# A change to a kernel

A Trainium2 kernel in Tile. Each change is traced through the code before it is run; then its result is given, and at the end why.

## The inputs

From the reference program:

~~~python
D_MODEL = 1024
BATCH = 1
SEQ = 256
DEPTH = 1
ATT_HEADS = 8
ATT_HEAD_DIM = 128
ATT_WIDTH = ATT_HEADS * ATT_HEAD_DIM
MOBA_BLOCK = 256
MOBA_TOPK = 3
Q_CHUNK = 128
ROPE_THETA = 500000.0
ROPE_DIM = ATT_HEAD_DIM // 4
GDN_HEADS = 8
GDN_KDIM = 128
GDN_VDIM = 128
GDN_KWIDTH = GDN_HEADS * GDN_KDIM
GDN_VWIDTH = GDN_HEADS * GDN_VDIM
CONV_WIDTH = 4
GDN_CHUNK = 64
EPS = 1e-6
NEG = -1e30
IN_SPLITS = [ATT_WIDTH, ATT_WIDTH, ATT_WIDTH, ATT_WIDTH,
             GDN_KWIDTH, GDN_KWIDTH, GDN_VWIDTH, GDN_VWIDTH,
             GDN_HEADS, GDN_HEADS,
             D_MODEL, D_MODEL]
IN_COLS = int(sum(IN_SPLITS))
IN_OFFSETS = [int(o) for o in np.cumsum(IN_SPLITS)[:-1]]
PLE_DIM = 256
MLA_HEADS = 8
MLA_NOPE_DIM = 64
MLA_ROPE_DIM = 32
MLA_V_DIM = 64
Q_LORA_RANK = 384
KV_LORA_RANK = 256
SB_HEADS = 8
SB_HEAD_DIM = 64
MLA_WIDTH = MLA_HEADS * MLA_V_DIM
SB_WIDTH = SB_HEADS * SB_HEAD_DIM
MIX_WIDTH = MLA_WIDTH + SB_WIDTH
ROPE_THETA_2 = 10000.0
Q_BLOCK = 128
def setup_inputs(seed=0):
    out = dict(first_inputs(seed))
    for name, value in second_inputs(seed + 1).items():
        if name != "x":
            out[name + "_2"] = value
    return out
def setup_inputs(seed=0):
    import zlib
    import numpy as np
    out = dict(_drawn_inputs(seed))
    spreads = {}
    factors = {'b_router_2': 2.797, 'b_gu_2': 8.0, 'b_dn_2': 8.0, 'g_ple_2': 22.497}
    for name, (base, spread) in spreads.items():
        noise = np.random.default_rng([zlib.crc32(name.encode()), seed]).standard_normal(out[name].shape)
        drawn = base * np.exp(spread * noise) if base else spread * noise
        out[name] = __import__('jax').numpy.asarray(drawn.astype(out[name].dtype))
    for name, factor in factors.items():
        out[name] = (out[name] * factor).astype(out[name].dtype)
    return out
~~~

## The kernel

This version passes the check below. Parts that the changes do not touch are left out, as marked.

~~~python
from contextlib import ExitStack
import concourse.bass as bass
import concourse.tile as tile
from concourse import mybir
from concourse._compat import with_exitstack
F32 = mybir.dt.float32
F32R = mybir.dt.float32r
I32 = mybir.dt.int32
U32 = mybir.dt.uint32
AF = mybir.ActivationFunctionType
ALU = mybir.AluOpType
AX = mybir.AxisListType
P = 128
S = 256
D = 1024
NEG = -1e30
EPS = 1e-6
LEVELS = (2, 4, 8, 16, 32, 64)
def _consts():
    import numpy as np
    r = np.arange(P)[:, None]
    c = np.arange(P)[None, :]
# ... lines 23 to 52 left out
_CARR, _COFF = _consts()
@with_exitstack
def tile_net(ctx: ExitStack, tc: tile.TileContext, a: dict, dbg=None):
    nc = tc.nc
    V, A, G, T, SY = nc.vector, nc.scalar, nc.gpsimd, nc.tensor, nc.sync
    dbg = dbg or {}
    cst = ctx.enter_context(tc.tile_pool(name="cst", bufs=1))
    st = ctx.enter_context(tc.tile_pool(name="st", bufs=1))
    sm = ctx.enter_context(tc.tile_pool(name="sm", bufs=4))
    hres = cst.tile([P, 2, D], F32, name="hres")
# ... lines 63 to 65 left out
    ctab = [cst.tile([P, cuts[i + 1] - cuts[i]], F32, name=f"C{i}") for i in range(2)]
    SY.dma_start(ctab[0], a["const"][:, :cuts[1]])
    def cc(k):
        o, n = _COFF[k]
        i = max(i for i in range(3) if cuts[i] <= o)
        return ctab[i][:, o - cuts[i]:o - cuts[i] + n]
    ident = cc("ident")
    RAW, HL = 3, 2
# ... lines 74 to 76 left out
    def slots():
        return sum(n_ for _, _, n_ in raws)
    def load(src, kc, n, pool=None, rows="(k p) n -> p k n"):
# ... lines 80 to 88 left out
        raw = pool.tile([P, 2048], F32, name=name, bufs=nb)
        SY.dma_start(raw[:, :kc * n].rearrange("p (k n) -> p k n", k=kc), src.rearrange(rows, p=P))
        return raw
    def piece(src, kc, n, raw=None, by=None):
        if raw is None:
            raw = load(src, kc, n)
        i = count[1] % sum(n_ for _, n_ in parts)
        count[1] += 1
        pool, nb = parts[0] if i < parts[0][1] else parts[1]
        hi = pool.tile([P, 2048], F32R, name="whi", bufs=nb)
        lo = pool.tile([P, 2048], F32R, name="wlo", bufs=nb)
        m = kc * n
        split(hi[:, :m], lo[:, :m], raw[:, :m], by)
        v = lambda t: t[:, :m].rearrange("p (k n) -> p k n", k=kc)
        return v(hi), v(lo)
    def rows_piece(W, i, pool=None):
        nh, k0 = i // 2, (i % 2) * 4
        return load(W[k0 * P:(k0 + 4) * P, nh * 512:(nh + 1) * 512], 4, 512, pool)
    def proj_rows(pp, w, W, xh, xl, evac, raw=(), wide=2, name="pm"):
        pcs = []
        for i in range(4):
# ... lines 110 to 113 left out
            else:
                pcs.append([])
                for q in range(2):
                    h_ = w.tile([P, 2, 512], F32R, name="w4")
                    l_ = w.tile([P, 2, 512], F32R, name="w4")
                    split(h_, l_, r_[:, q * 1024:(q + 1) * 1024].rearrange("p (k n) -> p k n", k=2))
                    pcs[-1] += [(h_[:, k], l_[:, k]) for k in range(2)]
        for t in range(2):
            ts = slice(t * P, (t + 1) * P)
            for nh in range(2):
                ps = pp.tile([P, 512], F32, name=name)
# ... lines 125 to 130 left out
    def proj_tok_g(pp, w, xh, xl, nk, n, evac, raw=None):
        ps = [pp.tile([P, 512], F32, name="pm") for _ in range(2)]
# ... lines 133 to 147 left out
    def proj_tok_first(pp, w, xh, xl, n, evac, between, raw=(None, None)):
        step = 2048 // n
        pcs = [piece(w[k0 * P:min(k0 + step, 8) * P], min(step, 8 - k0), n, raw[k0 // step]) for k0 in (0, step)]
        for t in range(2):
            ts = slice(t * P, (t + 1) * P)
            ps = pp.tile([P, 512], F32, name="pm")
# ... lines 154 to 161 left out
    def proj_T_g(pp, w, xh, xl, nk, evac, raw=None):
        ps = [pp.tile([P, 512], F32, name="pm") for _ in range(2)]
# ... lines 164 to 179 left out
    def drain(g):
        for _ in g:
            pass
    def proj_tok(*x):
        drain(proj_tok_g(*x))
    def proj_T(*x):
        drain(proj_T_g(*x))
# ... lines 187 to 206 left out
    class Pool:
        def __init__(self, pool, **bufs):
            self.pool, self.bufs = pool, bufs
        def tile(self, shape, dt, name):
            return self.pool.tile(shape, dt, name=name, bufs=self.bufs[name])
    class Pair:
        def __init__(self, w):
            self.t = [w.tile([P, 4, S], F32R, name="w4") for _ in range(2)]
        def __getitem__(self, key):
            _, c, sl = key if len(key) == 3 else (*key, slice(None))
            return self.t[c // 4][:, c % 4, sl]
        def part(self, c0, n, sl=slice(None)):
            assert c0 // 4 == (c0 + n - 1) // 4
            return self.t[c0 // 4][:, c0 % 4:c0 % 4 + n, sl]
    class Room:
        def __init__(self):
            t = st.tile([P, 2048], F32R, name="raw", bufs=RAW)
            self.t = t.rearrange("p (c s) -> p c s", c=8)
        def __getitem__(self, key):
            return self.t[key]
        def part(self, c0, n, sl=slice(None)):
            return self.t[:, c0:c0 + n, sl]
    class View:
        def __init__(self, pair, c0):
            self.p, self.c0 = pair, c0
        def __getitem__(self, key):
            return self.p[(key[0], key[1] + self.c0) + tuple(key[2:])]
    def rsqrt(ss, n, scale, eps, name):
        t = sm.tile([P, 16], F32, name="rs_t")
        r = sm.tile([P, 16], F32, name=name)
        V.tensor_scalar(t[:, :n], ss, scale, eps, ALU.mult, ALU.add)
        G.tensor_tensor(r[:, :n], t[:, :n], cc("nhalf")[:, :n], ALU.pow)
        return r
    def transpose(out, in_):
        k = in_.shape[0]
        T.transpose(out, in_, ident[:k, :k])
    def bc(ap, n):
        return ap[:, :, None].broadcast_to([ap.shape[0], ap.shape[1], n])
    def bm(ap, n):
        return ap[:, None, :].broadcast_to([ap.shape[0], n, ap.shape[1]])
    def split(hi, lo, src, by=None):
        A.copy(hi, src)
        (by or V).tensor_tensor(lo, src, hi.bitcast(F32), ALU.subtract)
    vT = cst.tile([P, 8 + P], F32, name="vT")
    voff = {"pre_norm_w": 0}
    v0 = cst.tile([8, P], F32, name="vrow0")
    SY.dma_start(v0, a["pre_norm_w"].rearrange("o (c p) -> (o c) p", p=P))
    SY.dma_start(hres[:, 1], xsrc[:, 1])
    def vec(n, i=0):
        return vT[:, voff[n] + i:voff[n] + i + 1]
    def vecs(n, i, k):
        return vT[:, voff[n] + i:voff[n] + i + k]
    def norm_T(wk, pm, x, gname, xh, xl, tiles=(0, 1)):
        us = {}
        for t in tiles:
            ss = sm.tile([P, 1], F32, name="n_ss")
            u = us[t] = wk.tile([P, D], F32, name="w4")
# ... lines 264 to 266 left out
        for t in tiles:
            for b in range(2):
                ps = pm.tile([P, 4, P], F32, name="pm")
                for j in range(4):
                    transpose(ps[:, j], us[t][:, (4 * b + j) * P:(4 * b + j + 1) * P])
                uT = wk.tile([P, 4, P], F32, name="w2")
# ... lines 273 to 275 left out
    def softmax_T(wk, pm, heads, qT, kT, scale, normalise, res):
        rsum = sm.tile([P, 2, 4], F32, name="sf_r")
        p1 = wk.tile([P, 4, 256], F32, name="w4")
        p0 = wk.tile([P, 4, 256], F32, name="w4")
        for t in range(2):
# ... lines 281 to 283 left out
            ssum = sm.tile([P, 4], F32, name="sf_s")
            mx = sm.tile([P, 4], F32, name="sf_m")
            for b in range(t + 1):
                ps = pm.tile([P, per, kn], F32, name="pm")
# ... lines 288 to 301 left out
        PT = []
        dst = [wk.tile([P, 4, P], F32, name="w2") for _ in range(3)]
        for i, (pr, k0) in enumerate(((p0, 0), (p1, 0), (p1, P))):
            ps = pm.tile([P, 4, P], F32, name="pm")
# ... lines 306 to 311 left out
    def rope(wk, dst, src, cos2, sin2, nh):
        t1 = wk.pool.tile([P, 8, 32], F32, name="rp1", bufs=2)[:, :nh]
        t2 = wk.pool.tile([P, 8, 32], F32, name="rp2", bufs=2)[:, :nh]
        V.tensor_tensor(t1, src, bm(cos2, nh), ALU.mult)
        V.tensor_tensor(t2[:, :, 0:16], src[:, :, 16:32], bm(sin2[:, 0:16], nh), ALU.mult)
        V.tensor_tensor(t2[:, :, 16:32], src[:, :, 0:16], bm(sin2[:, 16:32], nh), ALU.mult)
        V.tensor_tensor(dst, t1, t2, ALU.add)
    keep = Pool(ctx.enter_context(tc.tile_pool(name="keep", bufs=1)), w4=4)
    ORDER = "01kstvo"
    cp = ctx.enter_context(ExitStack())
    pp = cp.enter_context(tc.tile_pool(name="pp", bufs=4, space=bass.MemoryType.PSUM))
    with ExitStack() as c1:
        wk = c1.enter_context(tc.tile_pool(name="wk", bufs=1))
        pm = c1.enter_context(tc.tile_pool(name="ps", bufs=4, space=bass.MemoryType.PSUM))
        NB = {"w4": 18, "w2": 16, "w1": 4}
# ... lines 327 to 329 left out
        ps = pm.tile([P, P], F32, name="pm")
# ... lines 331 to 335 left out
        ctab.append(wk.tile([P, cuts[3] - cuts[2]], F32, name="C2"))
# ... lines 337 to 342 left out
        vr = wk.tile([P, P], F32, name="vrow1")
# ... lines 344 to 350 left out
        ps = pm.tile([P, P], F32, name="pm")
        transpose(ps[:, :at], vr[:at])
        V.tensor_copy(vT[:, 8:8 + at], ps[:, :at])
        gdnw = wk.tile([P, 1], F32, name="gdnw")
        V.tensor_scalar(gdnw, vec("gdn_norm_w"), 0.5, None, ALU.mult)
        cos2 = wk.tile([P, 2, 2, 16], F32, name="cos2")
        sin2 = wk.tile([P, 2, 2, 16], F32, name="sin2")
        c2f = cos2.rearrange("p t a b -> p t (a b)")
        s2f = sin2.rearrange("p t a b -> p t (a b)")
        def angles():
            posi = sm.tile([P, 2], I32, name="posi", bufs=1)
            SY.dma_start(posi, a["positions_2"].rearrange("o (t p) -> p (o t)", p=P))
            posf = sm.tile([P, 2], F32, name="posf", bufs=1)
            V.tensor_copy(posf, posi)
            ang = sm.tile([P, 2, 16], F32, name="ang", bufs=1)
            kk = sm.tile([P, 2, 16], F32, name="angk", bufs=1)
            V.tensor_tensor(ang, bc(posf, 16), bm(cc("inv2"), 2), ALU.mult)
            MAGIC = 12582912.0
            TWO_PI = 6.283185307179586
# ... lines 370 to 372 left out
            PI = 3.1415925
# ... lines 374 to 386 left out
        alog = wk.tile([P, 8], F32, name="alog")
        dtb = wk.tile([P, 8], F32, name="dtb")
        SY.dma_start(alog, a["a_log"].broadcast_to([P, 8]))
        SY.dma_start(dtb, a["dt_bias"].broadcast_to([P, 8]))
        bet = wk.tile([P, 2, 8], F32, name="bet")
        gg = wk.tile([P, 2, 8], F32, name="gg")
        expG = wk.tile([P, 2, 8], F32, name="expG")
        nexpG = wk.tile([P, 8], F32, name="nexpG")
        kdf = wk.tile([P, 8], F32, name="kdf")
        hbet = wk.tile([P, 2, 8], F32, name="hbet")
        def decays():
            hi, lo = piece(w_in[:, 8192:8208], 8, 16)
            ps = pp.tile([16, 256], F32, name="pm")
# ... lines 400 to 404 left out
            bt = w.tile([P, 256], F32, name="w1")
            A.copy(bt[:16], ps)
            yield 1.0
            ps = pm.tile([P, 2, 16], F32, name="pm")
# ... lines 409 to 414 left out
            ea = sm.tile([P, 8], F32, name="ea")
            A.activation(ea, alog, AF.Exp)
            sp = sm.tile([P, 2, 8], F32, name="sp")
# ... lines 418 to 423 left out
            ps = pm.tile([P, 4, 8], F32, name="pm")
# ... lines 425 to 427 left out
            Gc = sm.tile([P, 8], F32, name="Gc")
# ... lines 429 to 434 left out
        def conv_half(hh, res):
            for i in range(3):
                cv = w.tile([P, 4, S], F32, name="w4")
                def ev(b, ps, i=i, cv=cv):
                    xpad = wk.tile([P, 2, 260], F32, name="xpad", bufs=2)
# ... lines 440 to 449 left out
                    th = w.tile([P, 2, S], F32, name="w2")
# ... lines 451 to 459 left out
        def four(f):
            ps = pm.tile([P, 4, P], F32, name="pm")
            for j in range(4):
                f(j, ps[:, j])
            return ps
        def heads4(l, r):
            return four(lambda j, o: T.matmul(o, l(j), r(j), start=True, stop=True))
        def gdn_half(hh, cq, ck, cv):
            hs = slice(hh * 4, hh * 4 + 4)
            KQ = [w.tile([P, 4, 2, P], F32, name="w4") for _ in range(2)]
            KT = w.tile([P, 4, S], F32, name="w4")
            vb = w.tile([P, 2, 4, P], F32, name="w4")
            kdec = w.tile([P, 4, P], F32, name="w2")
            MT, QK, TT, Ts = [], [], [], []
            for t in range(2):
                ts = slice(t * P, (t + 1) * P)
                dm = w.tile([P, 4, P], F32, name="w2")
                gl = w.tile([P, 4, P], F32, name="w2")
# ... lines 478 to 484 left out
                for nm, src, sc in (("q", cq, P ** -0.5), ("k", ck, None)):
                    dst = tk[nm] = w.tile([P, 4, P], F32, name="w2")
                    ps = four(lambda j, o: transpose(o, src[:, j, ts]))
                    sq = w.tile([P, 4, P], F32, name="w2")
                    A.activation(sq, ps, AF.Square)
                    ss = sm.tile([P, 4], F32, name="l_ss")
# ... lines 491 to 496 left out
                kb = w.tile([P, 4, P], F32, name="w2")
# ... lines 498 to 507 left out
                mq = w.tile([P, 4, 2, P], F32, name="w4")
                for b in range(2):
                    ps = pm.tile([P, 2, 2, P], F32, name="pm")
# ... lines 511 to 516 left out
                tt = w.tile([P, 4, P], F32, name="w2")
# ... lines 518 to 521 left out
                tn = w.tile([P, 4, P], F32, name="w2")
# ... lines 523 to 526 left out
            for li, s in enumerate(LEVELS):
                ev = [Ts[t].rearrange("p h (b o s) -> p h b o s", o=2, s=s)[:, :, :, 0] for t in range(2)]
                ys, pss = [], []
                for t in range(2):
                    ps = pm.tile([P, 4, 64], F32, name="pm")
                    for j in range(4):
                        T.matmul(ps[:, j], MT[t][:, j], ev[t][:, j], start=True, stop=True)
                    y = w.tile([P, 4, 64], F32, name="w1")
# ... lines 535 to 537 left out
                if s == 64:
                    for t in range(2):
                        ps = pm.tile([P, 4, 64], F32, name="pm")
# ... lines 541 to 544 left out
                for t in range(2):
                    ps = pm.tile([P, 4, 64], F32, name="pm")
# ... lines 547 to 550 left out
                for t in range(2):
                    ps = four(lambda j, o: transpose(o, Ts[t][:, j]))
                    tt = w.tile([P, 4, P], F32, name="w2")
# ... lines 554 to 556 left out
            vn = [w.tile([P, 4, P], F32, name="w2") for _ in range(2)]
            st_ = w.tile([P, 4, P], F32, name="w2")
# ... lines 559 to 564 left out
            o = w.tile([P, 2, 4, P], F32, name="w4")
# ... lines 566 to 568 left out
            R = w.tile([P, 4, P], F32, name="w2")
# ... lines 570 to 581 left out
            oT = w.tile([P, 4, S], F32, name="w4")
            oTb[hh] = oT
            for t in range(2):
                sq = w.tile([P, 4, P], F32, name="w2")
                A.activation(sq, o[:, t], AF.Square)
                ss = sm.tile([P, 4], F32, name="l_ss")
# ... lines 588 to 595 left out
        def attn_proj(hh, tok):
            for i, nm in enumerate("qkv"):
                z = w.tile([P, 2, 4, P], F32, name="w4")
                def ev(t, ps, z=z, nm=nm):
                    p3 = ps.rearrange("p (h d) -> p h d", h=4)
                    A.copy(z[:, t], p3)
                    if nm != "v":
                        rope(w, z[:, t, :, 0:32], p3[:, :, 0:32], cc("cosa")[:, t * 32:t * 32 + 32],
                             cc("sina")[:, t * 32:t * 32 + 32], 4)
                base = i * 1024 + hh * 512
                yield from proj_tok_g(pp, w_in[:, base:base + 512], xh, xl, 8, 512, ev)
                tok[nm] = z
        def attn_half(hh, tok):
            qk = {}
            for nm in "qk":
                d = w.tile([P, 4, S], F32, name="w4")
# ... lines 612 to 618 left out
            PT, _ = res[0]
            oT = w.tile([P, 4, S], F32, name="w4")
# ... lines 621 to 625 left out
            ps = pm.tile([P, 4, P], F32, name="pm")
# ... lines 627 to 631 left out
        def z_half(base, hh, res):
            sz = w.tile([P, 4, S], F32, name="w4")
            def ev(b, ps):
                th = w.tile([P, 2, S], F32, name="w2")
                A.activation(th, ps, AF.Tanh, scale=0.5)
                V.scalar_tensor_tensor(sz[:, 2 * b:2 * b + 2], th, 1.0, ps, ALU.add, ALU.mult)
            yield from proj_T_g(pp, w_in[:, base + hh * 512:base + hh * 512 + 512], xh, xl, 8, ev)
            res.append(sz)
        def gate_half(br, hh, res):
            gt = w.tile([P, 4, S], F32, name="w4")
            def ev(b, ps):
                A.activation(gt[:, 2 * b:2 * b + 2], ps, AF.Tanh, scale=0.5)
            base = 8208 + br * 1024 + hh * 512
            yield from proj_T_g(pp, w_in[:, base:base + 512], xh, xl, 8, ev)
            res.append(gt)
# ... lines 647 to 669 left out
        mg = [w.tile([P, 4, S], F32, name="w4") for _ in range(2)]
# ... lines 671 to 676 left out
                def ev(b, ps, br=br, hh=hh):
                    g = gates[br * 2 + hh][:, 2 * b:2 * b + 2]
                    m = mg[hh][:, 2 * b:2 * b + 2]
                    if br == 0:
                        V.scalar_tensor_tensor(m, g, 1.0, ps, ALU.add, ALU.mult)
                    else:
                        V.scalar_tensor_tensor(g, g, 1.0, ps, ALU.add, ALU.mult)
                        V.tensor_tensor(m, m, g, ALU.add)
# ... lines 685 to 691 left out
        pnw = w.tile([P, D], F32, name="w4")
        SY.dma_start(pnw, a["post_norm_w"].broadcast_to([P, D]))
        oo = [w.tile([P, D], F32, name="w4") for _ in range(2)]
        ssq = sm.tile([P, 2, 2], F32, name="po_ss")
        def ev(t, nh, ps):
            o = oo[t][:, nh * 512:nh * 512 + 512]
            A.copy(o, ps)
            j = w.tile([P, 512], F32, name="w2")
# ... lines 700 to 702 left out
            s1 = sm.tile([P, 1], F32, name="po_s1")
# ... lines 704 to 716 left out
        cq = w.tile([P, 2, 384], F32, name="w4")
        ckv = w.tile([P, 2, 288], F32, name="w4")
        kr = sm.tile([P, 2, 1, 32], F32, name="kr", bufs=1)
        lh = Pair(w)
        ll = Pair(w)
        qtok = [w.tile([P, 8, 96], F32, name="w4") for _ in range(2)]
        ktok = [w.tile([P, 8, 96], F32, name="w4") for _ in range(2)]
        vm = w.tile([P, 2, 8, 64], F32, name="w4")
        om = w.tile([P, 2, 8, 64], F32, name="w4")
        osb = w.tile([P, 2, 8, 64], F32, name="w4")
        def latent(src, n, c0_, gname):
            for t in range(2):
# ... lines 729 to 732 left out
                sq = w.tile([P, 512], F32, name="w2")
                ss = sm.tile([P, 1], F32, name="n_ss")
# ... lines 735 to 739 left out
                ps = pm.tile([P, 4, P], F32, name="pm")
                for j in range(m):
                    transpose(ps[:, j], sq[:, j * P:(j + 1) * P])
                uT = w.tile([P, 4, P], F32, name="w2")
# ... lines 744 to 746 left out
        def lora(g):
            def ev(t, ps):
                p3 = ps.rearrange("p (h d) -> p h d", h=4)
                q3 = qtok[t][:, 4 * g:4 * g + 4]
                A.copy(q3[:, :, 0:64], p3[:, :, 0:64])
                rope(w, q3[:, :, 64:96], p3[:, :, 64:96], c2f[:, t], s2f[:, t], 4)
            yield from proj_tok_g(pp, a["w_uq_2"][0][:, g * 384:(g + 1) * 384], lh, ll, 3, 384, ev)
            def ev2(t, ps):
                p3 = ps.rearrange("p (h d) -> p h d", h=4)
                A.copy(ktok[t][:, 4 * g:4 * g + 4, 0:64], p3[:, :, 0:64])
                A.copy(vm[:, t, 4 * g:4 * g + 4], p3[:, :, 64:128])
            yield from proj_tok_g(pp, a["w_ukv_2"][0][:, g * 512:(g + 1) * 512], View(lh, 4), View(ll, 4), 2, 512, ev2)
        def mla(g):
            qT = w.tile([P, 4, S], F32, name="w4")
            kT = w.tile([P, 4, S], F32, name="w4")
            for src, dst in ((qtok, qT), (ktok, kT)):
                for t in range(2):
                    ps = pm.tile([P, 4, P], F32, name="pm")
# ... lines 765 to 771 left out
            for t in range(2):
                ps = pm.tile([P, 4, 64], F32, name="pm")
# ... lines 774 to 779 left out
        SC = 64 ** -0.5
        uneg = w.tile([P, P], F32, name="w1")
        def stick(g, qsT, ksT):
            sp0 = w.tile([P, 4, S], F32, name="w4")
            sp1 = w.tile([P, 4, P], F32, name="w2")
            ls0 = w.tile([P, 4, S], F32, name="w4")
            ls1 = w.tile([P, 4, P], F32, name="w2")
            zs = []
            for par in range(2):
                rs = slice(64 * par, 64 * par + 64)
                hs = slice(2 * par, 2 * par + 2)
                z0 = pm.tile([P, 2, S], F32, name="pm")
                z1 = pm.tile([P, 2, P], F32, name="pm")
# ... lines 793 to 798 left out
                for z, sp, ls in ((z0, sp0[:, hs], ls0[:, hs]), (z1, sp1[:, hs], ls1[:, hs])):
# ... lines 800 to 802 left out
                    zz = w.tile([P, 2, S], F32, name="w2")[:, :, :z.shape[2]]
# ... lines 804 to 812 left out
            for b in range(2):
                ps = pm.tile([P, 2, S], F32, name="pm")
# ... lines 815 to 819 left out
            ps = pm.tile([P, 4, P], F32, name="pm")
# ... lines 821 to 827 left out
            for t in range(2):
                ps = pm.tile([P, 4, 64], F32, name="pm")
# ... lines 830 to 838 left out
        def out_T(src, t, c0_, gname):
            ts = slice(t * P, (t + 1) * P)
            sf = src[:, t].rearrange("p h d -> p (h d)")
            sq = w.tile([P, 512], F32, name="w2")
            ss = sm.tile([P, 1], F32, name="n_ss")
# ... lines 844 to 846 left out
            ps = pm.tile([P, 4, P], F32, name="pm")
            for j in range(4):
                transpose(ps[:, j], sq[:, j * P:(j + 1) * P])
            uT = w.tile([P, 4, P], F32, name="w2")
# ... lines 851 to 853 left out
        def out_part(t, nh, hi, lo, c0_):
            ts = slice(t * P, (t + 1) * P)
            mh, ml = turned
            ps = acc[2 * t + nh]
            for k in range(4):
                T.matmul(ps, mh[:, c0_ + k, ts], hi[:, k], start=c0_ + k == 0, stop=False)
                T.matmul(ps, mh[:, c0_ + k, ts], lo[:, k], start=False, stop=False)
                T.matmul(ps, ml[:, c0_ + k, ts], hi[:, k], start=False, stop=c0_ + k == 7)
        def out_first():
            while len(ready) < 2:
                yield 0.0
            turned.extend(Pair(keep) for _ in range(2))
            for t in range(2):
                out_T(om, t, 0, "g_out_mla_2")
                yield 0.0
            pcs.extend(piece(None, 4, 512, w_) for w_ in wo[:2])
            acc.extend(pp.tile([P, 512], F32, name="pm") for _ in range(4))
            for t in range(2):
                out_part(t, 0, *pcs[0], 0)
                yield 0.0
        def fill2():
# ... lines 875 to 880 left out
            qsT = w.tile([P, 4, S], F32, name="w4")
            ksT = w.tile([P, 4, S], F32, name="w4")
            yield from proj_T_g(pp, w_in2[:, 672:1184], xh, xl, 8, lambda b, ps: A.activation(qsT[:, 2 * b:2 * b + 2], ps, AF.Copy, scale=SC))
            for c_ in ORDER:
# ... lines 885 to 892 left out
                elif c_ == "v":
                    v_ = w.tile([P, 2, 512], F32, name="w4")
# ... lines 895 to 912 left out
    raw2 = ctx.enter_context(tc.tile_pool(name="raw2", bufs=1))
    raws += [(raw2, "raw", RAW2), (raw2, "whi", 2), (raw2, "wlo", 2), (st, "whi", HL), (st, "wlo", HL)]
    parts.append((raw2, 2))
    NE = 32
    NJ = 15
    wgu = a["w_gu_2"].rearrange("o e d f -> (o e d) f")
    wdn = a["w_dn_2"].rearrange("o e d f -> (o e d) f")
    def pieces(units):
        for i in range(len(units) + 1):
            if i < len(units):
                rs = [p["row"]() for p in units[i]["places"]]
                for k in range(8):
                    for r in rs:
                        yield wgu[bass.ds(r + k * P, P)], 1, 2 * D, "(k p) n -> p k n"
            if i:
                rs = [p["row"]() for p in units[i - 1]["places"]]
                for q in range(4):
                    for r in rs:
                        yield wdn[bass.ds(r + q * 2 * P, 2 * P)], 2, D, "(p k) n -> p k n"
    def ahead_or_none(order):
        for src, kc, m, rows in order:
            return load(src, kc, m, None, rows), kc, m
    def ahead(order, n, pool=None):
        return [(load(src, kc, m, pool, rows), kc, m) for src, kc, m, rows in (next(order) for _ in range(n))]
    def in_register(ap):
        r = []
        def row():
            if not r:
                r.append(nc.values_load(ap, engines=[mybir.EngineType.SP], min_val=0, max_val=NE - 1) * D)
            return r[0]
        return row
    with ExitStack() as c3:
        kp = c3.enter_context(tc.tile_pool(name="kp", bufs=1))
        vm_ = kp.tile([P, 2, NE], F32, name="vm_")
        gate = kp.tile([P, 2, NE], F32, name="gate")
        sel = kp.tile([P, 2, NE], F32, name="sel")
        selp = kp.tile([P, 2, NE], F32, name="selp")
        ov = kp.tile([P, NE], F32, name="ov")
        st0 = kp.tile([P, NE], F32, name="st0")
        ce = kp.tile([P, NE], F32, name="ce")
        cnt = kp.tile([P, NE], F32, name="cnt")
        vo = kp.tile([P, 2], F32, name="vo")
        eidi = kp.tile([P, NE], I32, name="eidi")
        vp = kp.tile([P, 2, NE], F32, name="vp")
        gp = kp.tile([P, 2, NE], F32, name="gp")
        o0 = kp.tile([P, NE], F32, name="o0")
        novi = kp.tile([P, 1], I32, name="novi")
        bguT = kp.tile([P, NE, 16], F32, name="bguT")
        lgs = [kp.tile([P, NE], F32, name="lg", bufs=2) for _ in range(2)]
        m8 = [kp.tile([P, 8], F32, name="m8", bufs=2) for _ in range(2)]
# ... lines 963 to 965 left out
        DBL, NS = 15, 3
        def place(i):
            col = lambda x, y: lambda t: (x if i < NS else y)[:, t, i:i + 1]
            bias = lambda: bguT[:, i]
            v = [col(vm_, vp)] + [lambda t: vo[:, t:t + 1]] * (i == DBL)
            return dict(v=v, g=col(gate, gp), bias=lambda: bguT[:, i],
                        row=(lambda: i * D) if i < NS else in_register(eidi[0:1, i:i + 1]))
        def unit(ps_, i):
            return dict(places=ps_, at=i)
        def kind(b):
            return "pair" if len(b["places"]) == 2 else "double" if len(b["places"][0]["v"]) == 2 else "single"
        def rows_of(b):
            return [(v, p["g"]) for p in b["places"] for v in p["v"]]
        with ExitStack() as c4:
            wk = c4.enter_context(tc.tile_pool(name="wk3", bufs=1))
            pm = c4.enter_context(tc.tile_pool(name="pm3", bufs=4, space=bass.MemoryType.PSUM))
            gmo = wk.tile([P, D], F32, name="gmo")
            SY.dma_start(gmo, a["g_moe_2"].broadcast_to([P, D]))
            brt = wk.tile([P, NE], F32, name="brt")
            SY.dma_start(brt, a["b_router_2"].broadcast_to([P, NE]))
            wr = wk.tile([P, 8, NE], F32, name="wr")
            SY.dma_start(wr, a["w_router_2"][0].rearrange("(k p) e -> p k e", p=P))
            sums = wk.tile([P, 2, P], F32, name="sums")
            SY.dma_start(sums, a["const"][:, cuts[2]:cuts[2] + 2 * P].rearrange("p (a b) -> p a b", a=2))
            ones, ustr = sums[:, 0], sums[:, 1]
            brs = [wk.tile([P, 2 * P], F32, name="br", bufs=2) for _ in range(2)]
            for g in range(2):
                SY.dma_start(brs[g], a["b_gu_2"][0].rearrange("e (q f) -> (e q) f", f=2 * P)[g * P:(g + 1) * P])
            places = [place(i) for i in range(NE)]
            units = [unit(places[:1], 0)]
            for i in range(1, NE):
                if len(units[-1]["places"]) == 1 and len(units) > 1 and DBL not in (i, i - 1):
                    units[-1]["places"].append(places[i])
                else:
                    units.append(unit([places[i]], i))
            order = pieces(units)
            ready = ahead(order, RAW + RAW2 + 4)
            rr, ut = [], []
            us = [wk.tile([P, D], F32, name="u", bufs=2) for _ in range(2)]
            uTs = [wk.tile([P, 8, P], F32, name="uT", bufs=2) for _ in range(2)]
            ssq = sm.tile([P, 2, 2], F32, name="po_ss")
            def turn(t, b):
                hs = slice(b * 512, b * 512 + 512)
                V.tensor_tensor(us[t][:, hs], hres[:, t, hs], gmo[:, hs], ALU.mult)
                ps = pm.tile([P, 4, P], F32, name="pm")
# ... lines 1011 to 1013 left out
                sq = wk.tile([P, 512], F32, name="sq")
                A.activation(sq, hres[:, t, hs], AF.Square, accum_out=ssq[:, t, b:b + 1])
                if b:
                    s1 = sm.tile([P, 1], F32, name="po_s1")
                    V.tensor_tensor(s1, ssq[:, t, 0:1], ssq[:, t, 1:2], ALU.add)
                    rr.append(rsqrt(s1, 1, 1.0 / D, EPS, "n_r"))
            def choose(t):
                lg = lgs[t]
                ps = pm.tile([P, NE], F32, name="pm")
# ... lines 1023 to 1025 left out
                i8 = wk.tile([P, 8], U32, name="i8", bufs=2)
                f8 = wk.tile([P, 8], F32, name="f8", bufs=2)
# ... lines 1028 to 1033 left out
            for g in range(2):
                ps = pm.tile([P, 2, P], F32, name="pm")
# ... lines 1036 to 1054 left out
            ps = pm.tile([P, 3, NE], F32, name="pm")
# ... lines 1056 to 1063 left out
            for t in range(2):
                ut.append(keep.tile([P, D], F32, name="w4"))
                A.activation(ut[t], us[t], AF.Copy, scale=rr[t][:, :1])
        def gates():
            for t in range(2):
                nm = kp.tile([P, 1], F32, name="nm", bufs=2)
                lg = lgs[t]
                V.tensor_scalar(nm, m8[t][:, 0:1], -1.0, None, ALU.mult)
                A.activation(lg, lg, AF.Exp, bias=nm)
                V.tensor_tensor(lg, lg, sel[:, t], ALU.mult)
                sg = kp.tile([P, 1], F32, name="sg", bufs=2)
                V.tensor_reduce(sg, lg, AX.X, ALU.add)
                V.reciprocal(sg, sg)
                V.tensor_scalar(gate[:, t], lg, sg, None, ALU.mult)
            yield
        n0 = kp.tile([P, NE], F32, name="n0")
        def chosen():
            most, mi, mf = kp.tile([P, 8], F32, name="most"), kp.tile([P, 8], U32, name="mi"), kp.tile([P, 1], F32, name="mf")
            x = kp.tile([P, NE], F32, name="x")
# ... lines 1083 to 1094 left out
        def changes():
            V.tensor_scalar(n0, o0, -1.0, 1.0, ALU.mult, ALU.add)
            for src, dst, own in ((vm_, vp, vo), (gate, gp, None)):
                x2 = kp.tile([P, 2, NE], F32, name="x2")
                V.tensor_tensor(x2, src, bm(o0, 2), ALU.mult)
                e = kp.tile([P, 2], F32, name="e", bufs=2)
# ... lines 1101 to 1108 left out
            x3 = wk.tile([P, NE, 16], F32, name="sw", bufs=4)
            V.tensor_tensor(x3, bguT, bc(o0, 16), ALU.mult)
            e = kp.tile([P, 16], F32, name="e16")
            V.tensor_reduce(e, x3.rearrange("p e c -> p c e"), AX.X, ALU.add)
            V.tensor_tensor(x3, bc(o0, 16), bm(bguT[:, DBL], NE), ALU.mult)
            V.tensor_tensor(bguT, bguT, bc(n0, 16), ALU.mult)
            V.tensor_tensor(bguT, bguT, x3, ALU.add)
            V.tensor_copy(bguT[:, DBL], e)
            yield
        def overflow():
            V.tensor_scalar(ov, cnt, 64.0, None, ALU.is_gt)
            V.tensor_tensor(st0, ov, o0, ALU.mult)
            V.scalar_tensor_tensor(ov, cnt, 128.0, ov, ALU.is_gt, ALU.add)
            V.scalar_tensor_tensor(ov, cnt, 192.0, ov, ALU.is_gt, ALU.add)
            V.tensor_tensor(ov, ov, st0, ALU.subtract)
            cs = [ce, kp.tile([P, NE], F32, name="cs")]
            V.tensor_copy(cs[1], ov)
            for i in range(5):
                s_, d_ = cs[(i + 1) % 2], cs[i % 2]
                n = 1 << i
                V.tensor_copy(d_[:, :n], s_[:, :n])
                V.tensor_tensor(d_[:, n:], s_[:, n:], s_[:, :NE - n], ALU.add)
            yield
            V.tensor_copy(novi, ce[:, NE - 1:NE])
            V.tensor_tensor(st0, ce, ov, ALU.subtract)
            yield
        cp.close()
        wk = c3.enter_context(tc.tile_pool(name="wk4", bufs=1))
        ph = c3.enter_context(tc.tile_pool(name="ph", bufs=4, space=bass.MemoryType.PSUM))
        pm = c3.enter_context(tc.tile_pool(name="pm4", bufs=4, space=bass.MemoryType.PSUM))
        def mm(*x_, **y_):
            return tc.keep_in_program_order(T.matmul(*x_, **y_))
        def turn_(out, in_):
            k = in_.shape[0]
            return tc.keep_in_program_order(T.transpose(out, in_, ident[:k, :k]))
        def gather(b):
            vs = [v for v, _ in rows_of(b)]
            nb = len(vs)
            dd = wk.tile([P, 2, 2, 64], F32, name="dd", bufs=1)
            for t in range(2):
                for i in range(nb):
                    V.tensor_scalar(dd[:, t, i], iota, vs[i](t), None, ALU.is_equal)
            b["xs"] = wk.tile([P, 8, P], F32, name="xs", bufs=2)
            n = nb * 64
            yield
            for z in range(2):
                ps = pm.tile([P, 4, P], F32, name="pm")
                for c_ in range(4):
                    ds_ = slice((4 * z + c_) * P, (4 * z + c_ + 1) * P)
                    for t in range(2):
                        mm(ps[:, c_, :n], ut[t][:, ds_], dd[:, t, :nb], start=t == 0, stop=t == 1)
                A.copy(b["xs"][:, 4 * z:4 * z + 4, :n], ps[:, :, :n])
                yield
        def scatter_rows(b):
            dg = wk.tile([P, 2, 2, 64], F32, name="dg", bufs=1)
            rs = rows_of(b)
            for t in range(2):
                for i, (v, g) in enumerate(rs):
                    n = 3 - len(rs)
                    V.tensor_scalar(dg[:, t, i:i + n], bm(iota, n), v(t), g(t), ALU.is_equal, ALU.mult)
            yield
            ps = pm.tile([P, 2, P], F32, name="pm")
            for t in range(2):
                turn_(ps[:, t], dg[:, t].rearrange("p a s -> p (a s)"))
            b["oh"] = wk.tile([P, 2, P], F32R, name="ohT", bufs=3)
            b["gs"] = wk.tile([P, 1], F32, name="gs", bufs=3)
            V.tensor_scalar(b["oh"], ps, 0.0, None, ALU.is_gt)
            V.tensor_reduce(b["gs"], ps.rearrange("p t k -> p (t k)"), AX.X, ALU.add)
            yield
        def activation(b, z):
            kd = kind(b)
            n = 1 if kd == "single" else 2
            m = 8 // n
            if z < n:
                gl = []
                for i in range(2):
                    ps = pm.tile([P, m, 64 * n], F32, name="pm")
                    for c_ in range(m):
                        q, k = (z * m + c_) // 2, c_ % 2
                        h = b["hs"][i][:, q * 2 * P + k:(q + 1) * 2 * P:2]
                        if n == 1:
                            mm(ps[:, c_], h, cc("fold"), start=True, stop=True)
                        else:
                            turn_(ps[:, c_], h)
                    gl.append(ps)
                for i in range(2):
                    ps = gl[i]
                    g = gl[i] = wk.tile([P, m, 64 * n], F32, name="sw", bufs=4)
                    cs = slice(i * 8 + z * m, i * 8 + z * m + m)
                    if kd == "pair":
                        bi = bguT[:, b["at"]:b["at"] + 2, cs].rearrange("p e c -> p c e")
                        bi = bi[:, :, :, None].broadcast_to([P, m, 2, 64])
                        V.tensor_tensor(g.rearrange("p c (e s) -> p c e s", e=2), ps.rearrange("p c (e s) -> p c e s", e=2), bi, ALU.add)
                    else:
                        V.tensor_tensor(g, ps, bc(b["places"][0]["bias"]()[:, cs], 64 * n), ALU.add)
                    if i:
                        V.tensor_scalar(g, g, 7.0, -7.0, ALU.min, ALU.max)
                    else:
                        V.tensor_scalar(g, g, 7.0, None, ALU.min)
                        A.activation(g, g, AF.Silu, scale=1.702)
                g, l = gl
                V.scalar_tensor_tensor(g, l, 1.0, g, ALU.add, ALU.mult)
                act = wk.tile([P, m, 64 * n], F32, name="act", bufs=4)
                A.activation(act, g, AF.Copy, scale=1 / 1.702)
                b["act"].append(act)
                yield
        def gated(b, yp, room):
            b["y"] = yh, yl = [wk.tile([P, D], F32R, name=nm, bufs=nb) for nm, nb in (room or (("yh", 1), ("yl", 1)))]
            for n_ in range(2):
                ns = slice(n_ * 512, n_ * 512 + 512)
                A.activation(yh[:, ns], yp[n_], AF.Copy, scale=b["gs"])
                V.scalar_tensor_tensor(yl[:, ns], yp[n_], b["gs"], yh[:, ns].bitcast(F32), ALU.mult, ALU.subtract)
        def combine(b, tiles=(0, 1)):
            for t in tiles:
                pss = [pm.tile([P, 512], F32, name="pm") for _ in range(2)]
                for nh in range(2):
                    ns = slice(nh * 512, nh * 512 + 512)
                    for i, y in enumerate(b["y"]):
                        mm(pss[nh], b["oh"][:, t], y[:, ns], start=i == 0, stop=i == 1)
                for nh in range(2):
                    o = hres[:, t, nh * 512:nh * 512 + 512]
                    V.tensor_tensor(o, o, pss[nh], ALU.add)
                yield
        def bias_of(ev):
            br = wk.tile([P, 512], F32, name="sw", bufs=4)[:8, :2 * P]
            SY.dma_start(br, a["b_gu_2"][0].rearrange("e (q f) -> e q f", f=2 * P)[bass.ds(ev, 1)].rearrange("o q f -> (o q) f"))
            ps = pm.tile([P, 2, 8], F32, name="pm")
            for k in range(2):
                turn_(ps[:, k], br[:, k::2])
            bi = wk.tile([P, 16], F32, name="bie")
            V.tensor_copy(bi.rearrange("p (q k) -> p k q", k=2), ps)
            return bi
        def run(units, order, ready, more=None, room=None):
            more = more or {}
            n = len(units)
            held = []
            def refill():
                while len(ready) < slots() - 1 - len(held):
                    r = ahead_or_none(order)
                    if r is None:
                        return
                    ready.append(r)
            def nxt():
                if not ready:
                    ready.extend(ahead(order, 1))
                raw, kc, m = ready.pop(0)
                return raw[:, :kc * m].rearrange("p (k n) -> p k n", k=kc)
            def products(kd, outs, chunk, x, ws, z, nchunks, js=(0, 1)):
                for j in js:
                    o = outs[j]
                    sl = slice(j * 512, j * 512 + 512)
                    if kd == "double":
                        mm(o, x(None, chunk), ws[0][:, z, sl], start=chunk == 0, stop=chunk == nchunks - 1)
                        continue
                    for i in range(2):
                        if kd == "pair":
                            c_, w_, zz = chunk, ws[i], z
                            first, last = c_ == 0, c_ == nchunks - 1
                        else:
                            c_ = chunk + i
                            w_, zz = (ws[i], z) if len(ws) == 2 else (ws[0], z + i)
                            first, last = c_ < 2, c_ >= nchunks - 2
                        mm(o[64 * i:64 * i + 64], x(i, c_), w_[:, zz, sl], start=first, stop=last)
            todo = []
            def start(g):
                next(g, None)
                todo.append(g)
            def flush():
                for g in todo:
                    drain(g)
                todo.clear()
            def after(i):
                todo.extend(f(held) for f in more.get(i, ()))
            drain(gather(units[0]))
            after(-1)
            if n > 1:
                start(gather(units[1]))
            flush()
            done = []
            for i in range(n + 1):
                if i < n:
                    b = units[i]
                    kd = kind(b)
                    xs = b["xs"]
                    x = lambda h, c_: xs[:, c_] if h is None else xs[:, c_, 64 * h:64 * h + 64] if kd == "pair" else xs[:, c_, :64]
                    hp = [ph.tile([P, 512], F32, name="ph") for _ in range(4)]
                    k = 0
                    while k < 8:
                        ws = [nxt() for _ in range(1 if kd == "double" else 2)]
                        products(kd, hp, k, x, ws, 0, 8, range(4))
                        refill()
                        k += 2 if kd == "single" else 1
                    b["act"] = []
                    b["hs"] = [wk.tile([P, D], F32, name="hs", bufs=2) for _ in range(2)]
                    for j in (0, 2, 1, 3):
                        (V.tensor_copy if j // 2 else A.copy)(b["hs"][j // 2][:, j % 2 * 512:j % 2 * 512 + 512], hp[j])
                    if i + 2 < n:
                        start(gather(units[i + 2]))
                    sc = scatter_rows(b)
                    next(sc)
                    todo += [activation(b, 0), sc, activation(b, 1)]
                if i:
                    b = units[i - 1]
                    kd = kind(b)
                    act = b["act"]
                    m = 8 // len(act)
                    half = lambda t_, c_: t_[:, c_ % m]
                    x = lambda h, c_: (half(act[c_ // m], c_) if h is None else
                                       half(act[c_ // m], c_)[:, 64 * h:64 * h + 64] if kd == "pair" else half(act[c_ // m], c_))
                    yp = [pm.tile([P, 512], F32, name="pm") for _ in range(2)]
                    for q in range(4):
                        ws = [nxt() for _ in b["places"]]
                        for z in range(0, 2, 2 if kd == "single" else 1):
                            products(kd, yp, 2 * q + z, x, ws, z, 8)
                        refill()
                    gated(b, yp, room)
                    if i == n:
                        done.append(b)
                    else:
                        todo.append(combine(b))
                flush()
                after(i)
            flush()
            return done[0]
        def load_biases(held):
            bdn.extend(wk.tile([P, 512], F32, name="bdn", bufs=2) for _ in range(2))
            for nh in range(2):
                nc.gpsimd.dma_start(bdn[nh][:NE], a["b_dn_2"][0][:, nh * 512:nh * 512 + 512])
            yield
        def biases(held):
            gT = wk.tile([P, 2, P], F32, name="gT")
            ps = pm.tile([P, 2, P], F32, name="pm")
            for t in range(2):
# ... lines 1342 to 1344 left out
            for nh in range(2):
                for t in range(2):
                    ns = slice(nh * 512, nh * 512 + 512)
                    ps = pm.tile([P, 512], F32, name="pm")
# ... lines 1349 to 1352 left out
        def blocks(held):
            nov.append(nc.values_load(novi[0:1, 0:1], min_val=0, max_val=NJ))
            yield
        def further():
# ... lines 1357 to 1359 left out
            with tc.If(nov[0] > 0):
                with tc.For_i(0, nov[0]) as jv:
                    ji = wk.tile([P, 2], I32, name="ji")
                    cur = wk.tile([P, 2, 2], F32, name="cur")
                    oh = wk.tile([P, NE], F32, name="oh")
                    x1 = wk.tile([P, NE], F32, name="x1")
                    bs = wk.tile([P, 2], F32, name="bs")
                    jf = wk.tile([P, 1], F32, name="jf")
# ... lines 1368 to 1393 left out
        def load_embed(held):
            held.append(1)
            pt = wk.tile([P, 2, 256], F32, name="bdn", bufs=2)
            nc.gpsimd.dma_start(pt, a["p_2"][0, 0].rearrange("(t p) d -> p t d", p=P))
            emb.extend((load(a["w_ple_proj_2"][0], 2, D), pt))
            yield
        def embed(held):
            w_, pt = emb
            ps = pm.tile([P, 2, 2, P], F32, name="pm")
# ... lines 1403 to 1405 left out
            pT = wk.tile([P, 2, S], F32, name="sw", bufs=4)
# ... lines 1407 to 1409 left out
            pv.extend(keep.tile([P, D], F32, name="w4") for _ in range(2))
            for t in range(2):
                for nh in range(2):
                    ps = pm.tile([P, 512], F32, name="pm")
# ... lines 1414 to 1418 left out
        first = [lambda held, g=g: g() for g in (chosen, gates, changes, overflow)]
        last = run(units, order, ready, {-1: first, 2: [load_biases], 3: [biases], 4: [blocks], len(units) - 4: [load_embed], len(units) - 3: [embed]})
        if "h3" in dbg:
            SY.dma_start(dbg["h3"].rearrange("(t p) d -> p t d", p=P), hres)
# ... lines 1423 to 1428 left out
        gf = wk.tile([P, D], F32, name="xs", bufs=2)
# ... lines 1430 to 1432 left out
        ssq = sm.tile([P, 2, 2], F32, name="po_ss")
        rr = []
        def total(t):
            s1 = sm.tile([P, 1], F32, name="po_s1")
            V.tensor_tensor(s1, ssq[:, t, 0:1], ssq[:, t, 1:2], ALU.add)
            return rsqrt(s1, 1, 1.0 / D, EPS, "n_r")
        for t in range(2):
            ts = slice(t * P, (t + 1) * P)
            drain(combine(last, (t,)))
            for b in range(2):
                ps = pm.tile([P, 4, P], F32, name="pm")
                for j in range(4):
                    transpose(ps[:, j], hres[:, t, (4 * b + j) * P:(4 * b + j + 1) * P])
                uT = wk.tile([P, 4, P], F32, name="sw", bufs=4)
                V.tensor_tensor(uT, ps, bc(vecs("g_ple_2", 4 * b, 4), P), ALU.mult)
                split(xh.part(4 * b, 4, ts), xl.part(4 * b, 4, ts), uT)
            for b in range(2):
                sg = wk.tile([P, 512], F32, name="sw", bufs=4)
# ... lines 1451 to 1454 left out
        ssq = sm.tile([P, 2, 2], F32, name="po_ss")
        og = {}
        def ev(t, nh, ps):
            ns = slice(nh * 512, nh * 512 + 512)
            o = hres[:, t, ns]
            sg = wk.tile([P, 512], F32, name="sw", bufs=4)
# ... lines 1461 to 1464 left out
            og[nh] = wk.tile([P, D], F32, name="hs", bufs=2)[:, :512]
# ... lines 1466 to 1477 left out
_INS = ["x", "pre_norm_w", "w_in", "conv_w", "a_log", "dt_bias", "gdn_norm_w", "w_branch_a", "w_branch_b", "w_out",
# ... lines 1479 to 1481 left out
def kernel(**inputs):
# ... lines 1483 to 1487 left out
    for name in _INS + ["const"]:
        v = np.ascontiguousarray(_CARR if name == "const" else inputs[name])
        arrays[f"in_{name}_dram"] = v
        aps[name] = nc.dram_tensor(f"in_{name}_dram", v.shape, mybir.dt.from_np(v.dtype), kind="ExternalInput").ap()
    aps["out"] = nc.dram_tensor("out_0_dram", (1, S, D), F32, kind="ExternalOutput").ap()
# ... lines 1493 to 1497 left out
~~~

## The check

Each version is built for the chip and then run in the instruction-level simulator with its race detector on. The run must end, and the outputs must be finite and agree with the reference within bounds. A version can fail by a data race, a semaphore race, a deadlock, NaN or inf, wrong values, a read of memory that it has not written, or a refusal by the build. The simulator fills memory that was never written with NaN and refuses most reads of bytes that still belong to an earlier tile. Tile gives a tile its slot at its first write; tiles of one tag take their slots in the order in which the code first writes them, while other ready work may be reordered; a deadlock over slots is found when the kernel is built. The race detector takes semaphore waits and drains, with what follows from them, as order. Queue order serves between TensorE's matmuls and transposes, except in the row-tile case below; on another engine it does not order a compute instruction's write after an earlier compute instruction's read, whatever the distance. It also counts as data races, when nothing orders them, two engines on one PSUM bank and 32-partition quadrant, reads included; two matmuls from different row tiles of one tiling mode into one bank and quadrant; and two Pool instructions in which different Q7 cores both read or both write the same 16 partitions, the cores being counted from each operand's start partition. A wait on an engine's compute instruction covers its earlier compute instructions. Most reads of SBUF or PSUM bytes last written under another tensor's name are refused, padding included.

## Change 1, to the kernel above

~~~diff
--- before.py
+++ after.py
@@ -1144,7 +1144,7 @@
         def gather(b):
             vs = [v for v, _ in rows_of(b)]
             nb = len(vs)
-            dd = wk.tile([P, 2, 2, 64], F32, name="dd", bufs=1)
+            dd = wk.tile([P, 2, 2, 64], F32, name="dd", bufs=2)
             for t in range(2):
                 for i in range(nb):
                     V.tensor_scalar(dd[:, t, i], iota, vs[i](t), None, ALU.is_equal)
@@ -1281,8 +1281,6 @@
                 todo.extend(f(held) for f in more.get(i, ()))
             drain(gather(units[0]))
             after(-1)
-            if n > 1:
-                start(gather(units[1]))
             flush()
             done = []
             for i in range(n + 1):
@@ -1302,8 +1300,8 @@
                     b["hs"] = [wk.tile([P, D], F32, name="hs", bufs=2) for _ in range(2)]
                     for j in (0, 2, 1, 3):
                         (V.tensor_copy if j // 2 else A.copy)(b["hs"][j // 2][:, j % 2 * 512:j % 2 * 512 + 512], hp[j])
-                    if i + 2 < n:
-                        start(gather(units[i + 2]))
+                    for u_ in units[i + 2:i + 3] if i else units[1:3]:
+                        start(gather(u_))
                     sc = scatter_rows(b)
                     next(sc)
                     todo += [activation(b, 0), sc, activation(b, 1)]
~~~

### Trace

1. The hunks:
 - `dd` in `gather` goes from `bufs=1` to `bufs=2`; shape [P, 2, 2, 64] F32, 1024 bytes per partition per slot, pool `wk4`.
 - In `run`, `start(gather(units[1]))` under `if n > 1` is removed from between `after(-1)` and `flush()`.
 - In the loop, `if i + 2 < n: start(gather(units[i + 2]))` becomes a loop over `units[i + 2:i + 3] if i else units[1:3]`. Tags touched: `dd`, `xs`, `pm`.

2. Which gathers are issued? Building `units` gives [0], [1,2], [3,4], ..., [13,14], [15], [16,17], ..., [30,31]: 17 units. Before the loop, unit 0 is gathered. Trip 0 takes `units[1:3]`, units 1 and 2. Trip 1 takes unit 3, trip 8 unit 10, trip 14 unit 16, and trips 15 and 16 give empty slices. Each unit is gathered once, in index order. With one unit, `units[1:3]` is empty, as the old guard gave; with two, it yields unit 1.

3. Is unit 1's `xs` ready for trip 1? `start` runs `next(g)`, which writes `dd` and sets `b["xs"]`; the rest is put in `todo`. Trip 0's `flush()` drains it, with `A.copy(b["xs"][:, 4 * z:4 * z + 4, :n], ps[:, :, :n])` for z = 0, 1. Trip 1 then reads `xs = b["xs"]`, so producers precede readers in the code and Tile adds the semaphore.

4. Can `dd` deadlock? In trip 0 both `next` calls write `dd` before either gather's matmuls are issued. With one slot, unit 2's write would need unit 1's release, which comes later. With two: unit 0 in slot 0, unit 1 in slot 1, unit 2 in slot 0, whose only readers are unit 0's gather matmuls, issued before the loop. Unit 3 in trip 1 takes slot 1 after unit 1's matmuls from trip 0. No wait points forward.

5. Does `xs` with `bufs=2` hold three live tiles? Unit 0 takes one slot, unit 1 the other at its first `A.copy` in trip 0. Unit 2 needs unit 0's slot. Unit 0's products, `products(kd, hp, k, x, ws, 0, 8, range(4))`, all come earlier in trip 0. The TensorE order kept by `mm` puts products first, then gathers 1 and 2. Unit 2's copy waits on work already ahead of it.

6. PSUM: each drained gather takes two `pm` tiles and evacuates each by `A.copy`. `drain` runs gather 1 wholly before gather 2, then `activation(b, 0)`, which holds two. Four slots rotate with evacuations behind every write. `next(sc)` only writes `dg`; its PSUM tile is taken after activation 0. Two live tiles do not share a bank.

7. Does unit 1 read different values now? Formerly its `dd` comparisons preceded `chosen`, `gates`, `changes` and `overflow`; now these are flushed first. Places 1 and 2 satisfy `i < NS`, so `col` selects `vm_`. The printed `changes` forms `x2` from `src` and names `vp` as `dst`; some of its lines are left out, and so are some of `chosen`. `scatter_rows(units[1])` reads `vm_` in trip 1, after those generators in both versions, and must agree with the gather. A later gather read can therefore only match that scatter better. Unit 2 reads `vp`, still after `changes`.

8. Uninitialised parts? Unit 1 is a pair: `nb` = 2, `dd[:, t, :2]` fully written for t = 0, 1, and `n` = 128 fills `xs`. Unit 0, single, writes and reads 64 columns. For the double unit 15, both `v` entries are written. The operands and engines are unchanged, so operand legality does not move.

9. Removed block: it held no explicit wait. VectorE's new neighbours are the `hs` copies before and `dg` writes after, on separate tiles; slot reuse across engines is ordered by Tile's semaphores. `further` is left out in part; if it calls `run` with one unit, step 2 covers it.

10. Space: growth is 1024 bytes per partition. `RAW2` and the constant widths are among omitted lines, so the total cannot be formed; this remains the only open exposure.

11. The riskiest new access is unit 2's `dd` write while unit 1's is still unread; the line `name="dd", bufs=2` closes it, and unit 0's products before the copy close the matching `xs` question. The forecast is a pass, with a small doubt over space.

Verdict before the run: it passes the check (chance of passing: 88 in 100).

### Result

The version passed the check.

## Why change 1 passed

A near version read memory that it had not written, or went out of bounds:

~~~text
RuntimeError: Attempt to read data for sbuf tensor gate_5493 (id: 662) accessed memory that's potentially conflicting with
  - w4_4316 (line 211, id: 500)
~~~

From that version to this one:

~~~diff
--- before.py
+++ after.py
@@ -1145,5 +1145,5 @@
             vs = [v for v, _ in rows_of(b)]
             nb = len(vs)
-            dd = wk.tile([P, 2, 2, 64], F32, name="dd", bufs=1)
+            dd = wk.tile([P, 2, 2, 64], F32, name="dd", bufs=2)
             for t in range(2):
                 for i in range(nb):
@@ -1282,4 +1282,5 @@
             drain(gather(units[0]))
             after(-1)
+            flush()
             done = []
             for i in range(n + 1):
~~~

`flush()` is the line that keeps the change right. `after(-1)` only appends `chosen`, `gates`, `changes` and `overflow` to `todo`, and none of their bodies runs until `flush()` drains the list. In trip 0, `next(sc)` runs the start of `scatter_rows(units[0])`, whose `V.tensor_scalar(dg[:, t, i:i + n], bm(iota, n), v(t), g(t), ALU.is_equal, ALU.mult)` reads a column of `gate`. The printed writer of `gate` is `V.tensor_scalar(gate[:, t], lg, sg, None, ALU.mult)` in `gates`.

The near version has no `flush()` before the loop, so `gates` first runs in trip 0's own `flush()`, after `next(sc)` was traced. Tile orders accesses as the code writes them, so the read has no earlier write. The message names `gate_5493` over bytes of `w4_4316`. The instruction is not named, but `next(sc)` in trip 0 holds the only printed read of `gate` ahead of `gates`.

The rule comes from the check's text and the message: most reads of bytes still belonging to an earlier tile are refused. The removed `start(gather(units[1]))` stood before the same `flush()`, which the passing version keeps.

On a chip. No chip run of this version is shown, and a pass in the simulator leaves that open.

The trace in hindsight. The forecast was right. Step 7 came nearest, since it says the generators "are flushed first", but it follows only `vm_` and `vp` and never asks who writes `gate` before `next(sc)` in trip 0.

Step 6, "`next(sc)` only writes `dg`", is true of its writes but leaves out its reads of `v(t)` and `g(t)`; `g(t)` is the read of `gate` that has no earlier write in the near version.

Step 8, "the double unit 15", is false: place 15 is unit 8; unit 15 is places 28 and 29.

Step 11 names unit 2's `dd` write as riskiest. With one slot it would wait for unit 1's matmuls, which do not depend on it, so no cycle follows from the printed lines.

Step 7 rested partly on left-out lines of `chosen` and `changes`, steps 9 and 10 on other left-out lines. The pass settles the space doubt.

To carry over. When a change moves work around a `flush()` of deferred generators, list every tile those generators write and check that each is written, in code order, before its first read, including reads made by a `next` that starts another generator early.
